# A change to a kernel

A Trainium2 kernel in raw Bass. Each change is traced through the code before it is run; then its result is given, and at the end why.

## The inputs

From the reference program:

~~~python
D_MODEL = 1024
BATCH = 1
SEQ = 512
DEPTH = 1
GDN_HEADS = 8
GDN_HEAD_DIM = 128
GDN_WIDTH = GDN_HEADS * GDN_HEAD_DIM
GDN_CHUNK = 64
CONV_K = 5
DIL_GROUPS = ((128, 1), (512, 4), (2048, 16))
DIL_N_GROUPS = 3
DIL_HEADS_PER_GROUP = 4
DIL_HEADS = DIL_N_GROUPS * DIL_HEADS_PER_GROUP
DIL_HEAD_DIM = 128
DIL_WIDTH = DIL_HEADS * DIL_HEAD_DIM
DIL_OUT_WIDTH = DIL_HEADS_PER_GROUP * DIL_HEAD_DIM
DIL_BLOCK = 64
REL_BUCKETS = 32
REL_MAX_DIST = 1024
D_FF = 4 * D_MODEL
EPS = 1e-6
NEG = -1e30
C_QA = 0
C_KA = C_QA + GDN_WIDTH
C_VA = C_KA + GDN_WIDTH
C_ZA = C_VA + GDN_WIDTH
C_AF = C_ZA + GDN_WIDTH
C_AB = C_AF + GDN_HEADS
C_BF = C_AB + GDN_HEADS
C_BB = C_BF + GDN_HEADS
C_QB = C_BB + GDN_HEADS
C_KB = C_QB + DIL_WIDTH
C_VB = C_KB + DIL_WIDTH
C_GA = C_VB + DIL_WIDTH
C_GB = C_GA + D_MODEL
IN_COLS = C_GB + D_MODEL
GRID_W = 64
HEAD_DIM = 64
RWKV_HEADS = 8
RWKV_WIDTH = RWKV_HEADS * HEAD_DIM
DECAY_RANK = 64
ICLR_RANK = 64
GATE_RANK = 128
NA_HEADS = 8
N_GROUPS = 4
def setup_inputs(seed=0):
    out = dict(first_inputs(seed))
    for name, value in second_inputs(seed + 1).items():
        if name != "x":
            out[name + "_2"] = value
    return out
def setup_inputs(seed=0):
    import zlib
    import numpy as np
    out = dict(_drawn_inputs(seed))
    spreads = {}
    factors = {'norm1_g_2': 5.305,
     'w_up_f_2': 3.574,
     'w_up_b_2': 3.596,
     'k_a_2': 2.777,
     'lnx_g_2': 64.0,
     'lnx_b_2': 64.0,
     'q_gain_2': 25.886,
     'k_gain_2': 27.119,
     'rpb_2': 31.662,
     'b_gate_2': 25.955,
     'norm2_g_2': 11.932,
     'b_router_group_2': 64.0,
     'b_router_expert_2': 28.2,
     'k_k_2': 7.341}
    for name, (base, spread) in spreads.items():
        noise = np.random.default_rng([zlib.crc32(name.encode()), seed]).standard_normal(out[name].shape)
        drawn = base * np.exp(spread * noise) if base else spread * noise
        out[name] = __import__('jax').numpy.asarray(drawn.astype(out[name].dtype))
    for name, factor in factors.items():
        out[name] = (out[name] * factor).astype(out[name].dtype)
    return out
~~~

## The kernel

This version passes the check below. Parts that the changes do not touch are left out, as marked.

~~~python
import math
from contextlib import ExitStack, contextmanager
from collections import namedtuple
import numpy as np
import concourse.bass as bass
from concourse import mybir
F32 = mybir.dt.float32
F32R = mybir.dt.float32r
ALU = mybir.AluOpType
ACT = mybir.ActivationFunctionType
AX = mybir.AxisListType.X
U32 = mybir.dt.uint32
ds = bass.ds
P = 128
T = 512
NT = T // P
D = 1024
KT = D // P
# ... lines 19 to 36 left out
NEXP, NGRP, DE = 32, 4, 256
# ... lines 38 to 92 left out
    return bass.AP(tensor=row.tensor, offset=row.offset, ap=[[0, parts], [1, width]])
# ... lines 94 to 98 left out
    def link(self, ins):
        self.n += 1
        ins.then_inc(self.sem, 1)
        self.eng.wait_ge(self.sem, self.n)
# ... lines 103 to 106 left out
class Phase:
    def __init__(self, nc, name, sems):
        self.nc, self.name, self.names = nc, name, sems
    def __enter__(self):
        self.ctx = ExitStack()
        self.ctx.__enter__()
        self.used = []
        self.s = namedtuple("Semaphores", self.names)(*[self.sem(n) for n in self.names.split()])
        return self
    def sem(self, name):
        self.used.append(self.nc.alloc_semaphore(name=f"{self.name}_{name}"))
        return self.used[-1]
    def sems(self, name, n):
        return [self.sem(f"{name}{i}") for i in range(n)]
    def sb(self, name, shape, dt=F32):
        return self.ctx.enter_context(self.nc.sbuf_tensor(f"{self.name}_{name}", shape, dt))
    def banks(self, n=8):
        return [self.ctx.enter_context(self.nc.psum_tensor(f"{self.name}_bank{i}", [P, 512], F32)) for i in range(n)]
    def block(self):
        return self.ctx.enter_context(self.nc.Block())
    def __exit__(self, *failed):
        if failed[0] is not None:
            return False
        self.ctx.__exit__(None, None, None)
        self.nc.clear_and_free_semaphores(self.used)
        self.nc.all_engine_barrier()
        return False
def norm_phase(nc, G, name, ln_row, first=None, add_row=None, rows_dram=None):
    with Phase(nc, name, "x_in ln_in const_in mean root h_ready turned rows_out chain") as ph:
# ... lines 136 to 139 left out
        bank = ph.banks()
        block = ph.block()
        rows = [r for r in (add_row, ln_row) if r is not None]
# ... lines 143 to 202 left out
def attention_phase(nc, G, w_in, rel_bias, hot, band, lines_dram):
    W9 = 9
    with Phase(nc, "att", "small line_mm lines_ready lines_out toep proj logits logits_taken "
# ... lines 206 to 220 left out
        bank = ph.banks()
# ... lines 222 to 228 left out
        def _(sp):
# ... lines 230 to 241 left out
            with sp.Fori(1, DHG) as i:
                for n in range(W9):
                    col = sp.snap(i * P + cols[n])
                    used = sp.snap(i * W9 + (n + 1 - W9))
# ... lines 246 to 248 left out
        def _(pe):
# ... lines 250 to 262 left out
            def turn(i, rho):
                pe.wait_ge(s.p_ready, i * SIG + (rho + 1))
                pe.wait_ge(s.pt_ready, i * SIG + (rho + 1))
                for j in range(6):
                    ins = pe.transpose(bank[5 + j // 4][:, (j % 4) * P:(j % 4 + 1) * P], L[:, rho, j * P:(j + 1) * P], G.c("ident"))
                ins.then_inc(s.turned, 1)
# ... lines 269 to 298 left out
        def _(act):
            act.sem_inc(s.copied, 3)
            act.sem_inc(s.pt_ready, 1)
            with act.Fori(0, DHG) as i:
# ... lines 303 to 318 left out
                def turn(rho):
                    act.wait_ge(s.turned, i * SIG + (rho + 1))
                    act.activation(PT[:, rho % 2, 0:512], bank[5][:, :], ACT.Copy)
                    act.activation(PT[:, rho % 2, 512:768], bank[6][:, 0:256], ACT.Copy).then_inc(s.pt_ready, 1)
# ... lines 323 to 376 left out
def invert_pe(pe, G, s, NTm, Tm, Wm, Xs, banks, i2, i14, meanwhile=None):
# ... lines 378 to 426 left out
def gdn_phase(nc, G, w_in, dt_row, alog_row, convw, norm_col):
    with Phase(nc, "gdn", "small ab abs_ sc1 sc2 sc3 gd cum cums sm_ready proj cb conv silu sq ssq rn qk kvt tok "
# ... lines 429 to 473 left out
        bank = ph.banks()
# ... lines 475 to 482 left out
        def _(sp):
# ... lines 484 to 490 left out
            with sp.Fori(1, GH) as i:
                for n in range(4):
                    col = sp.snap(i * P + cols[n])
                    used = sp.snap(i * 4 + (n + 1 - 4))
# ... lines 495 to 825 left out
def products(pe, bank, left, right, pairs, start=True, stop=True):
    for n, (l, r) in enumerate(pairs):
        pe.matmul(bank, left(0, l), right(0, r), start=(start and n == 0), stop=False)
        pe.matmul(bank, left(0, l), right(1, r), start=False, stop=False)
        ins = pe.matmul(bank, left(1, l), right(0, r), start=False, stop=(stop and n == len(pairs) - 1))
    return ins
def merge_phase(nc, G, name, w_a, w_b, wg_dram, cols, gate_bias=None):
    ka, kb = w_a.shape[0] // P, w_b.shape[0] // P
    with Phase(nc, name, "h_h h_l high low mm sig part mixed bias_in bias_h") as ph:
        s = ph.s
        a_ready, b_ready, g_ready = (ph.sems(n, 2) for n in ("a_ready", "b_ready", "g_ready"))
# ... lines 837 to 845 left out
        bank = ph.banks()
# ... lines 847 to 901 left out
        def _(act):
# ... lines 903 to 917 left out
            for k in range(KT):
                act.activation(hh[:, k, :], G.hT[:, k, :], ACT.Copy).then_inc(s.h_h, 1)
# ... lines 920 to 933 left out
        def _(dve):
            dve.sem_inc(s.mixed, 2)
            for k in range(KT):
                dve.wait_ge(s.h_h, k + 1)
                dve.tensor_tensor(hl[:, k, :], G.hT[:, k, :], hh[:, k, :], ALU.subtract).then_inc(s.h_l, 1)
            if gate_bias is not None:
                dve.wait_ge(s.bias_in, 16)
            with dve.Fori(0, KT // 2) as i:
                for j in range(2):
                    if gate_bias is not None:
                        dve.wait_ge(s.mixed, i * 2 + (j + 1))
                        dve.tensor_scalar(gbh[:, j:j + 1, :], gb[:, ds(i * 2 + j, 1), :], 1.0, None, ALU.mult).then_inc(s.bias_h, 1)
                for j in range(2):
# ... lines 947 to 950 left out
                    dve.tensor_tensor(G.mT[:, ds(i * 2 + j, 1), :], sg[:, j, 0:1, :], sg[:, j, 1:2, :], ALU.add).then_inc(s.mixed, 1)
def out_phase(nc, G, name, w_out, residual):
    with Phase(nc, name, "w_h w_l m_h m_l done") as ph:
        s = ph.s
        w_ready = ph.sems("w_ready", KT)
# ... lines 956 to 958 left out
        bank = ph.banks()
# ... lines 960 to 983 left out
        def _(pool):
            for k in range(KT):
                pool.wait_ge(s.w_h, k + 1)
                pool.tensor_tensor(ws[:, k, 1], wr[:, k, :], ws[:, k, 0], ALU.subtract).then_inc(s.w_l, 1)
        @block.vector
        def _(dve):
            for k in range(KT):
                dve.wait_ge(s.m_h, k + 1)
                dve.tensor_tensor(ms[:, k, 1], G.mT[:, k, :], ms[:, k, 0], ALU.subtract).then_inc(s.m_l, 1)
# ... lines 993 to 999 left out
def ffn_phase(nc, G, groups, view_up, view_down):
    with Phase(nc, "ff", "up_in down_in up_h up_l down_h down_l h_h h_l up relu square he_h he_l down added zero") as ph:
        s = ph.s
        wu = ph.sb("wu", [P, KT, DE])
        wd = ph.sb("wd", [P, 2, D])
        wus = ph.sb("wus", [P, 2, 2, KT, DE], F32R)
        wds = ph.sb("wds", [P, 2, 2, 2, D], F32R)
        he = ph.sb("he", [P, 2, T])
# ... lines 1008 to 1011 left out
        bank = ph.banks()
        block = ph.block()
        last = groups // 2 - 1
        @block.sync
        def _(sp):
            def load_up(g):
                sp.dma_start(wu[:], view_up(g)).then_inc(s.up_in, 16)
            def load_down(g):
                sp.dma_start(wd[:], view_down(g)).then_inc(s.down_in, 16)
# ... lines 1021 to 1034 left out
        def _(pool):
            def low_up(i, j):
                pool.wait_ge(s.up_h, i * 2 + (j + 1))
                pool.tensor_tensor(wus[:, j, 1], wu[:], wus[:, j, 0], ALU.subtract).then_inc(s.up_l, 1)
            def low_down(i, j):
                pool.wait_ge(s.down_h, i * 2 + (j + 1))
                pool.tensor_tensor(wds[:, j, 1], wd[:], wds[:, j, 0], ALU.subtract).then_inc(s.down_l, 1)
# ... lines 1042 to 1051 left out
        def _(pe):
# ... lines 1053 to 1061 left out
            def down(i, j):
                pe.wait_ge(s.down_l, i * 2 + (j + 1))
                pe.wait_ge(s.he_l, i * 2 + (j + 1))
                for o in range(8):
                    t, half = o // 2, o % 2
                    pe.wait_ge(s.added, (i * 2 + j) * 8 + (o + 1))
                    ins = products(pe, bank[4 + o % 4][:, :], lambda part, f: hes[:, j, part, f, t * P:(t + 1) * P],
                                   lambda part, f: wds[:, j, part, f, half * 512:(half + 1) * 512], [(0, 0), (1, 1)])
                    ins.then_inc(s.down, 1)
# ... lines 1071 to 1080 left out
        def _(act):
            act.sem_inc(s.relu, 4)
# ... lines 1083 to 1088 left out
            def high_down(i, j):
                act.wait_ge(s.down_in, i * 32 + (j * 16 + 16))
                if not (isinstance(i, int) and i == 0):
                    act.wait_ge(s.down, i * 16 + 8 * (j - 1))
                act.activation(wds[:, j, 0], wd[:], ACT.Copy).then_inc(s.down_h, 1)
            def units(i, j):
# ... lines 1095 to 1100 left out
                if not (isinstance(i, int) and i == 0):
                    act.wait_ge(s.down, i * 16 + 8 * (j - 1))
                act.activation(hes[:, j, 0], he[:], ACT.Copy).then_inc(s.he_h, 1)
            for k in range(KT):
                act.activation(hh[:, k, :], G.hT[:, k, :], ACT.Copy).then_inc(s.h_h, 1)
# ... lines 1106 to 1125 left out
        def _(dve):
            dve.sem_inc(s.added, 4)
            for k in range(KT):
                dve.wait_ge(s.h_h, k + 1)
                dve.tensor_tensor(hl[:, k, :], G.hT[:, k, :], hh[:, k, :], ALU.subtract).then_inc(s.h_l, 1)
            dve.memset(G.Y[:], 0.0).then_inc(s.zero, 1)
            dve.wait_ge(s.zero, 1)
            def hidden(i, j):
                for f in range(2):
                    dve.wait_ge(s.relu, (i * 2 + j) * 2 + (f + 1 + 4))
                    if f == 0 and not (isinstance(i, int) and i == 0 and j == 0):
                        dve.wait_ge(s.he_l, i * 2 + j)
                    dve.tensor_tensor(he[:, f, :], rl[:, f, :], rl[:, f, :], ALU.mult).then_inc(s.square, 1)
                dve.wait_ge(s.he_h, i * 2 + (j + 1))
                dve.tensor_tensor(hes[:, j, 1], he[:], hes[:, j, 0], ALU.subtract).then_inc(s.he_l, 1)
            def add(i, j):
                for o in range(8):
                    y = G.Y[:, o // 2, (o % 2) * 512:(o % 2 + 1) * 512]
                    dve.wait_ge(s.down, (i * 2 + j) * 8 + (o + 1))
# ... lines 1145 to 1148 left out
            hidden(0, 1)
            add(0, 0)
            hidden(1, 0)
            add(0, 1)
            with dve.Fori(1, last) as i:
                hidden(i, 1)
                add(i, 0)
                hidden(i + 1, 0)
                add(i, 1)
# ... lines 1158 to 1164 stand in the diff
        s = ph.s
        wr = ph.sb("wr", [P, KT, NR])
        br = ph.sb("br", [P, NR])
        lg = ph.sb("lg", [P, NT, NR])
        w4 = ph.sb("w4", [P, 4, NT, NGRP])
        w32 = ph.sb("w32", [P, 5, NT, NEXP])
        c1 = ph.sb("c1", [P, 10, NT])
# ... lines 1172 to 1182 stand in the diff
        def _(sp):
            sp.dma_start(wr[:], w_router.rearrange("(k p) c -> p k c", p=P)).then_inc(s.ins, 16)
            sp.dma_start(br[:], bcast_rows(b_router, 1, NR)).then_inc(s.ins, 16)
        @block.tensor
        def _(pe):
            pe.wait_ge(s.ins, 32)
            for t in range(NT):
                for k in range(KT):
                    ins = pe.matmul(bank[0][:, t * NR:(t + 1) * NR], G.hT[:, k, t * P:(t + 1) * P], wr[:, k, :],
# ... lines 1192 to 1194 left out
            for t in range(NT):
                for u in range(t + 1):
                    pe.matmul(bank[1][:, t * NEXP:(t + 1) * NEXP], G.c("lt" if u == t else "ones"), both[:, u, :],
                              start=(u == 0), stop=(u == t))
            for u in range(NT):
                ins = pe.matmul(bank[1][:, NT * NEXP:(NT + 1) * NEXP], G.c("ones"), both[:, u, :], start=(u == 0), stop=(u == NT - 1))
# ... lines 1201 to 1207 stand in the diff
        def _(act):
            act.wait_ge(s.dif, 1)
            act.activation(w4[:, 1], w4[:, 1], ACT.Exp).then_inc(s.e1, 1)
            act.wait_ge(s.dif, 2)
            act.activation(c1[:, 6], c1[:, 6], ACT.Exp).then_inc(s.e2, 1)
        @block.vector
        def _(dve):
            c = Chain(dve, s.chain)
            def wide(col, n):
                return col.unsqueeze(2).to_broadcast([P, NT, n])
            def first_max(x, n, value, mask, work):
                index = G.c("idx", 0, n).unsqueeze(1).to_broadcast([P, NT, n])
                c.link(dve.tensor_reduce(value, x, AX, ALU.max))
                c.link(dve.tensor_tensor(work, x, wide(value, n), ALU.is_equal))
# ... lines 1222 to 1227 stand in the diff
            g, e = lg[:, :, 0:NGRP], lg[:, :, NGRP:NR]
            first_max(g, NGRP, c1[:, 0], w4[:, 0], w4[:, 2])
            dve.tensor_tensor(w4[:, 1], g, wide(c1[:, 0], NGRP), ALU.subtract).then_inc(s.dif, 1)
            dve.wait_ge(s.e1, 1)
            c.link(dve.tensor_reduce(c1[:, 1], w4[:, 1], AX, ALU.add))
            c.link(dve.reciprocal(c1[:, 2], c1[:, 1]))
            em, el = w32[:, 0], w32[:, 1]
            for q in range(NGRP):
                ins = dve.tensor_scalar(em[:, :, 8 * q:8 * q + 8], w4[:, 0, :, q:q + 1].to_broadcast([P, NT, 8]), 1.0, None, ALU.mult)
# ... lines 1237 to 1244 left out
            dve.tensor_tensor(c1[:, 6], c1[:, 4], c1[:, 3], ALU.subtract).then_inc(s.dif, 1)
            dve.wait_ge(s.e2, 1)
            c.link(dve.tensor_scalar(c1[:, 7], c1[:, 6], 1.0, None, ALU.add))
            c.link(dve.reciprocal(c1[:, 7], c1[:, 7]))
            c.link(dve.tensor_tensor(weight[:, :, 0], c1[:, 7], c1[:, 2], ALU.mult))
            dve.tensor_tensor(weight[:, :, 1], weight[:, :, 0], c1[:, 6], ALU.mult)
            mk = (w32[:, 2], w32[:, 3])
            dve.tensor_tensor(both[:], mk[0], mk[1], ALU.add).then_inc(s.picked, 1)
# ... lines 1253 to 1264 stand in the diff
                sh = 1 << m
                c.link(dve.tensor_copy(ne[:, dst, 0:sh], ne[:, src, 0:sh]))
                c.link(dve.tensor_tensor(ne[:, dst, sh:NEXP], ne[:, src, sh:NEXP], ne[:, src, 0:NEXP - sh], ALU.add))
                src, dst = dst, src
# ... lines 1269 to 1455 stand in the diff
    with Phase(nc, "fin", "sum out chain") as ph:
        s = ph.s
        got = ph.sems("got", 2 * NT)
        yg = ph.sb("yg", [P, 2 * NT, D])
# ... lines 1460 to 1466 left out
        def _(dve):
            c = Chain(dve, s.chain)
            for m in range(2 * NT):
# ... lines 1470 to 1474 left out
                else:
                    ins.then_inc(s.sum, 1)
        @block.sync
        def _(sp):
            for t in range(NT):
                sp.wait_ge(s.sum, t + 1)
                sp.dma_start(out[0, t * P:(t + 1) * P, :], G.X[:, t, :]).then_inc(s.out, 16)
            sp.wait_ge(s.out, 16 * NT)
def grid_attention_phase(nc, G, w_in, rpb, gains, pad_dram):
    with Phase(nc, "na", "rpb_in zeroed padded pad_out toep small proj copied sqd ssq rn qk pn logits taken negmax expd "
               "p_ready turned pt out out_taken bias_ready chain achain") as ph:
        s = ph.s
        w_ready = ph.sems("w_ready", 3)
# ... lines 1488 to 1500 left out
        bank = ph.banks()
# ... lines 1502 to 1505 left out
        def _(sp):
# ... lines 1507 to 1514 left out
            for h in range(8):
                for half in range(2):
                    src = bass.AP(tensor=pad_dram.tensor, offset=pad_dram.offset + (h * 15 + 1 - half) * 127,
                                  ap=[[1, 64], [127, 14], [1, 64]])
                    sp.dma_start(bias[64 * half:64 * half + 64, h], src).then_inc(s.toep, 16)
            with sp.Fori(1, 4) as i:
                for n in range(3):
                    col = sp.snap(i * P + cols[n])
                    used = sp.snap(i * 3 + (n + 1 - 3))
                    sp.wait_ge(s.proj, used)
                    sp.dma_start(wr[:, n], wv[:, :, ds(col, P)]).then_inc(w_ready[n], 16)
        @block.tensor
        def _(pe):
            with pe.Fori(0, 4) as i:
# ... lines 1529 to 1550 left out
                def turn(m):
                    pe.wait_ge(s.p_ready, i * 8 + (m + 1))
                    pe.wait_ge(s.pt, i * 8 + (m + 1))
                    for n in range(NT):
                        ins = pe.transpose(bank[5 + 2 * (m % 2)][:, n * P:(n + 1) * P], L[:, m % 4, n * P:(n + 1) * P], G.c("ident"))
                    ins.then_inc(s.turned, 1)
# ... lines 1557 to 1576 left out
        def _(act):
            c = Chain(act, s.achain)
            act.sem_inc(s.copied, 3)
            act.sem_inc(s.pt, 2)
            with act.Fori(0, 4) as i:
# ... lines 1582 to 1598 left out
                def turn(m):
                    act.wait_ge(s.turned, i * 8 + (m + 1))
                    act.activation(PT[:, m % 2, :], bank[5 + 2 * (m % 2)][:, :], ACT.Copy).then_inc(s.pt, 1)
# ... lines 1602 to 1608 left out
        def _(dve):
            c = Chain(dve, s.chain)
            dve.sem_inc(s.taken, 4)
            dve.sem_inc(s.out_taken, 1)
# ... lines 1613 to 1619 left out
            with dve.Fori(0, 4) as i:
# ... lines 1621 to 1628 left out
                def masked(m):
                    e, t, r = m // 4, m % 4, m % 4
                    if m >= 4:
                        dve.wait_ge(s.turned, i * 8 + (m - 3))
# ... lines 1633 to 1654 left out
def rwkv_pre_phase(nc, G, w_in, A, lw, af, gg):
    HR = 64
    with Phase(nc, "rp", "proj cb shifted act_done up lw_added out_done ins chain") as ph:
        s = ph.s
        w_ready = ph.sems("w_ready", 3)
# ... lines 1660 to 1668 left out
        bank = ph.banks()
# ... lines 1670 to 1740 left out
def rwkv_phase(nc, G, w_in, A, lw, af, gg):
    HR = 64
    with Phase(nc, "rw", "small proj cb shifted lwp cum cs ex sc kkp sq ssq rn feat ft tok gram nt x xs yz tw "
# ... lines 1744 to 1768 left out
        bank = ph.banks()
# ... lines 1770 to 1785 left out
        def _(sp):
# ... lines 1787 to 1790 left out
            with sp.Fori(1, 4) as i:
                for n in range(3):
                    col = sp.snap(i * P + n * RW)
                    used = sp.snap(i * 3 + (n + 1 - 3))
# ... lines 1795 to 1799 left out
        def _(pe):
            with pe.Fori(0, 4) as i:
# ... lines 1802 to 1827 left out
                for m, (ty, e, d) in enumerate(grams):
                    if m < 8 and m >= 3:
                        pe.wait_ge(s.tok, i * 5 + (m - 2))
# ... lines 1831 to 1884 left out
        def _(act):
            c = Chain(act, s.achain)
            with act.Fori(0, 4) as i:
# ... lines 1888 to 1902 left out
                for m in range(5):
                    act.wait_ge(s.feat, i * 5 + (m + 1))
                    dst = tk[:, m // 2, m % 2] if m < 4 else vtok[:]
                    act.activation(dst, four(bank[3 + m]), ACT.Copy).then_inc(s.tok, 1)
# ... lines 1907 to 1919 left out
        def _(dve):
            c = Chain(dve, s.chain)
            dve.sem_inc(s.fin, 1)
# ... lines 1923 to 1928 left out
            with dve.Fori(0, 4) as i:
# ... lines 1930 to 1934 left out
                for d in range(2):
                    dve.tensor_scalar(lwp[:, d], lw[:, d, :, ds(i * P, P)], -DECAY, None, ALU.mult).then_inc(s.lwp, 1)
# ... lines 1937 to 1945 left out
                for d in range(2):
# ... lines 1947 to 1954 left out
                    dve.tensor_tensor(ms[:, 3, d, :], ms[:, 1, d, :], ms[:, 0, d, :], ALU.subtract).then_inc(s.cs, 1)
# ... lines 1956 to 2010 left out
                dve.tensor_tensor(G.oaT[:, ds(i, 1), :], ysb[:].unsqueeze(1), gg[:, ds(i, 1), :], ALU.mult).then_inc(s.fin, 1)
# ... lines 2012 to 2044 left out
@contextmanager
def branches(nc, G, n):
    with nc.sbuf_tensor(f"oaT{n}", [P, KT, T], F32) as G.oaT, nc.sbuf_tensor(f"obT{n}", [P, NT, T], F32) as G.obT:
        yield
def build(nc, A, out):
# ... lines 2050 to 2056 stand in the diff
        G.X = ctx.enter_context(nc.sbuf_tensor("X", [P, NT, D], F32))
        G.hT = ctx.enter_context(nc.sbuf_tensor("hT", [P, KT, T], F32))
        G.c = lambda n, a=0, b=None: G.const[:, CC[n][0] + a:CC[n][0] + (CC[n][1] if b is None else b)]
        G.eps = ctx.enter_context(nc.sbuf_tensor("eps", [P, 4], F32))
        G.Y = ctx.enter_context(nc.sbuf_tensor("Y", [P, NT, D], F32))
        G.mT = G.Y[:].rearrange("p t (a c) -> p (t a) c", a=2)
        norm_phase(nc, G, "n1", A.ln_mix_pre, (A.x, A.const))
# ... lines 2064 to 2073 left out
        w_in2 = A.w_in_2[0]
        with branches(nc, G, 2):
            grid_attention_phase(nc, G, w_in2, A.rpb[0], A.gains, pad_dram)
            with nc.sbuf_tensor("af", [P, 2, 4, T], F32) as af:
                lw = G.Y[:].rearrange("p t d -> p (t d)").rearrange("p (d n c) -> p d n c", d=2, n=NT)
                gg = G.oaT[:, NT:2 * NT]
                rwkv_pre_phase(nc, G, w_in2, A, lw, af, gg)
                rwkv_phase(nc, G, w_in2, A, lw, af, gg)
# ... lines 2082 to 2094 stand in the diff
def group_of(view, g):
    return view[g] if isinstance(g, int) else view[ds(g, 1)].rearrange("a p k c -> p (a k) c")
def kernel(**inputs):
    import concourse.bacc as _bacc
    from concourse import mybir as _mybir
# ... lines 2100 to 2113 left out
~~~

## The check

Each version is built for the chip and then run in the instruction-level simulator with its race detector on. The run must end, and the outputs must be finite and agree with the reference within bounds. A version can fail by a data race, a semaphore race, a deadlock, NaN or inf, wrong values, a read of memory that it has not written, or a refusal by the build. The simulator fills memory that was never written with NaN and refuses most reads of bytes that still belong to an earlier tile.

## Change 1, to the kernel above

~~~diff
--- before.py
+++ after.py
@@ -1158,7 +1158,10 @@
             hidden(last, 1)
             add(last, 0)
             add(last, 1)
-SLOTS = 40
+HALF = 64
+OVER = 16
+PAIRS = (NEXP + OVER) // 2
+MORE = 7
 def router_phase(nc, G, w_router, b_router, rows, expert, place, weight):
     NR = NGRP + NEXP
     with Phase(nc, "rt", "ins mm dif e1 e2 picked counted sel listed chain") as ph:
@@ -1172,11 +1175,17 @@
         both = ph.sb("both", [P, NT, NEXP])
         cnt = ph.sb("cnt", [P, NT, NEXP])
         ne = ph.sb("ne", [P, 6, NEXP])
-        pos = ph.sb("pos", [P, 6, 2, NT])
+        pos = ph.sb("pos", [P, 8, 2, NT])
+        steps = ph.sb("steps", [P, 2, MORE])
+        seven = ph.sb("seven", [P, NEXP, MORE])
+        seven2 = ph.sb("seven2", [P, 2 * NT, MORE])
         R1 = ph.sb("R1", [P, 2, NT, P])
-        S1 = ph.sb("S1", [P, 2, NT, SLOTS])
-        past = ph.sb("past", [P, SLOTS, NEXP])
-        es = ph.sb("es", [P, SLOTS])
+        S1 = ph.sb("S1", [P, 2, NT, PAIRS])
+        past = ph.sb("past", [P, OVER, NEXP])
+        es = ph.sb("es", [P, OVER])
+        twice = ph.sb("twice", [P, PAIRS])
+        S2 = ph.sb("S2", [P, 2 * NT, PAIRS])
+        odd = ph.sb("odd", [P, 2 * NT, PAIRS])
         bank = ph.banks(3)
         block = ph.block()
         @block.sync
@@ -1201,7 +1210,7 @@
             ins.then_inc(s.counted, 1)
             pe.wait_ge(s.sel, 1)
             for m in range(2 * NT):
-                ins = pe.matmul(bank[2][:, 0:SLOTS], R1[:, m // NT, m % NT, :], S1[:, m // NT, m % NT, :],
+                ins = pe.matmul(bank[2][:, 0:PAIRS], R1[:, m // NT, m % NT, :], S1[:, m // NT, m % NT, :],
                                 start=(m == 0), stop=(m == 2 * NT - 1))
             ins.then_inc(s.listed, 1)
         @block.scalar
@@ -1222,6 +1231,9 @@
                 c.link(dve.tensor_tensor(work, work, index, ALU.mult))
                 c.link(dve.tensor_reduce(c1[:, 9], work, AX, ALU.max))
                 c.link(dve.tensor_tensor(mask, work, wide(c1[:, 9], n), ALU.is_equal))
+            dve.tensor_scalar(steps[:, 0], G.c("iota", 0, MORE), float(HALF), float(HALF), ALU.mult, ALU.add)
+            dve.tensor_scalar(steps[:, 1], G.c("iota", 0, MORE), float(HALF), float(HALF + 1), ALU.mult, ALU.add)
+            c.link(dve.tensor_scalar(twice[:], G.c("iota", 0, PAIRS), 2.0, None, ALU.mult))
             dve.wait_ge(s.mm, 1)
             c.link(dve.tensor_tensor(lg[:], bank[0][:, 0:NT * NR].rearrange("p (t c) -> p t c", t=NT),
                                      br[:].unsqueeze(1).to_broadcast([P, NT, NR]), ALU.add))
@@ -1253,12 +1265,9 @@
             dve.wait_ge(s.counted, 1)
             c.link(dve.tensor_copy(cnt[:], bank[1][:, 0:NT * NEXP].rearrange("p (t e) -> p t e", t=NT)))
             c.link(dve.tensor_copy(ne[:, 0], bank[1][:, NT * NEXP:(NT + 1) * NEXP]))
-            def steps(out, x, first, n, spare):
-                c.link(dve.tensor_scalar(out, x, float(first), None, ALU.is_ge))
-                for m in range(1, n):
-                    c.link(dve.tensor_scalar(spare, x, float(first + P * m), None, ALU.is_ge))
-                    c.link(dve.tensor_tensor(out, out, spare, ALU.add))
-            steps(ne[:, 1], ne[:, 0], 1, NT, ne[:, 2])
+            c.link(dve.tensor_tensor(seven[:], ne[:, 0].unsqueeze(2).to_broadcast([P, NEXP, MORE]),
+                                     steps[:, 1].unsqueeze(1).to_broadcast([P, NEXP, MORE]), ALU.is_ge))
+            c.link(dve.tensor_reduce(ne[:, 1], seven[:], AX, ALU.add))
             c.link(dve.tensor_copy(ne[:, 3], ne[:, 1]))
             src, dst = 3, 4
             for m in range(5):
@@ -1269,187 +1278,208 @@
             last = ne[:, src]
             c.link(dve.tensor_tensor(ne[:, 5], last, ne[:, 1], ALU.subtract))
             for q in range(2):
-                for what, table in ((0, cnt[:]), (1, ne[:, 5].unsqueeze(1).to_broadcast([P, NT, NEXP]))):
+                for what, table in ((0, cnt[:]), (1, ne[:, 5].unsqueeze(1).to_broadcast([P, NT, NEXP])),
+                                    (6, G.c("iota", 0, NEXP).unsqueeze(1).to_broadcast([P, NT, NEXP]))):
                     c.link(dve.tensor_tensor(w32[:, 4], mk[q], table, ALU.mult))
                     c.link(dve.tensor_reduce(pos[:, what, q, :], w32[:, 4], AX, ALU.add))
-            steps(pos[:, 2], pos[:, 0], P, NT - 1, pos[:, 5])
-            c.link(dve.tensor_tensor(pos[:, 3], pos[:, 1], pos[:, 2], ALU.add))
-            c.link(dve.scalar_tensor_tensor(pos[:, 4], pos[:, 2], -float(P), pos[:, 0], ALU.mult, ALU.add))
-            c.link(dve.scalar_tensor_tensor(pos[:, 5], pos[:, 3], float(P), pos[:, 4], ALU.mult, ALU.add))
-            dve.tensor_copy(place[:].rearrange("p t q -> p q t"), pos[:, 5])
+            at = pos[:, 0].rearrange("p q t -> p (q t)")
+            c.link(dve.tensor_tensor(seven2[:], at.unsqueeze(2).to_broadcast([P, 2 * NT, MORE]),
+                                     steps[:, 0].unsqueeze(1).to_broadcast([P, 2 * NT, MORE]), ALU.is_ge))
+            c.link(dve.tensor_reduce(pos[:, 2].rearrange("p q t -> p (q t)"), seven2[:], AX, ALU.add))
+            c.link(dve.scalar_tensor_tensor(pos[:, 4], pos[:, 2], -float(HALF), pos[:, 0], ALU.mult, ALU.add))
+            c.link(dve.tensor_scalar(pos[:, 3], pos[:, 2], 1.0, None, ALU.is_ge))
+            c.link(dve.tensor_tensor(pos[:, 5], pos[:, 1], pos[:, 2], ALU.add))
+            c.link(dve.tensor_scalar(pos[:, 5], pos[:, 5], float(NEXP - 1), None, ALU.add))
+            c.link(dve.tensor_tensor(pos[:, 5], pos[:, 5], pos[:, 6], ALU.subtract))
+            c.link(dve.tensor_tensor(pos[:, 5], pos[:, 5], pos[:, 3], ALU.mult))
+            c.link(dve.tensor_tensor(pos[:, 5], pos[:, 5], pos[:, 6], ALU.add))
+            c.link(dve.scalar_tensor_tensor(pos[:, 3], pos[:, 5], float(HALF), pos[:, 4], ALU.mult, ALU.add))
+            dve.tensor_copy(place[:].rearrange("p t q -> p q t"), pos[:, 3])
+            c.link(dve.tensor_tensor(S2[:], pos[:, 5].rearrange("p q t -> p (q t)").unsqueeze(2).to_broadcast([P, 2 * NT, PAIRS]),
+                                     twice[:].unsqueeze(1).to_broadcast([P, 2 * NT, PAIRS]), ALU.subtract))
+            s1 = S1[:].rearrange("p q t c -> p (q t) c")
+            c.link(dve.tensor_scalar(odd[:], S2[:], 1.0, None, ALU.is_equal))
+            c.link(dve.tensor_scalar(s1, S2[:], 0.0, None, ALU.is_equal))
+            c.link(dve.tensor_tensor(s1, s1, odd[:], ALU.add))
+            c.link(dve.tensor_reduce(pos[:, 7].rearrange("p q t -> p (q t)"), odd[:], AX, ALU.add))
+            c.link(dve.scalar_tensor_tensor(pos[:, 4], pos[:, 7], float(HALF), pos[:, 4], ALU.mult, ALU.add))
             for q in range(2):
                 for t in range(NT):
-                    dve.tensor_scalar(R1[:, q, t, :], G.c("iota"), pos[:, 4, q, t:t + 1], G.c("tok", t, t + 1), ALU.is_equal, ALU.mult)
-                    ins = dve.tensor_scalar(S1[:, q, t, :], G.c("iota", 0, SLOTS), pos[:, 3, q, t:t + 1], None, ALU.is_equal)
+                    ins = dve.tensor_scalar(R1[:, q, t, :], G.c("iota"), pos[:, 4, q, t:t + 1], G.c("tok", t, t + 1), ALU.is_equal, ALU.mult)
             ins.then_inc(s.sel, 1)
-            c.link(dve.tensor_tensor(past[:], last.unsqueeze(1).to_broadcast([P, SLOTS, NEXP]),
-                                     G.c("iota", 0, SLOTS).unsqueeze(2).to_broadcast([P, SLOTS, NEXP]), ALU.is_le))
+            c.link(dve.tensor_tensor(past[:], last.unsqueeze(1).to_broadcast([P, OVER, NEXP]),
+                                     G.c("iota", 0, OVER).unsqueeze(2).to_broadcast([P, OVER, NEXP]), ALU.is_le))
             c.link(dve.tensor_reduce(es[:], past[:], AX, ALU.add))
-            c.link(dve.tensor_scalar(expert[:], es[:], float(NEXP - 1), None, ALU.min))
+            dve.tensor_scalar(expert[:, 0:OVER], es[:], float(NEXP - 1), None, ALU.min)
+            dve.tensor_scalar(expert[:, OVER:2 * OVER], es[:], float(NEXP), None, ALU.is_lt)
             dve.wait_ge(s.listed, 1)
-            dve.tensor_copy(rows[:], bank[2][:, 0:SLOTS])
+            dve.tensor_copy(rows[:], bank[2][:, 0:PAIRS])
 def moe_phase(nc, G, w_gate, w_up, w_down, rows, expert, rows_dram, y_dram):
     with Phase(nc, "moe", "turned hg_in act_s hid turned2 heT gu down stored y0 y1") as ph:
         s = ph.s
-        gu_ready, dn_ready, h_in, y_out = (ph.sems(n, 2) for n in ("gu_ready", "dn_ready", "h_in", "y_out"))
-        wgu = ph.sb("wgu", [P, 2, KT, 2 * DE])
-        wd = ph.sb("wd", [P, 2, 2, D])
-        hg = ph.sb("hg", [P, 2, D])
-        hgT = ph.sb("hgT", [P, 2, KT, P])
-        sl = ph.sb("sl", [P, 2, DE])
-        he = ph.sb("he", [P, 2, DE])
-        heT = ph.sb("heT", [P, 2, 2, P])
-        yo = ph.sb("yo", [P, 2, D])
+        g_ready, u_ready, dn_ready = (ph.sems(n, 6) for n in ("g_ready", "u_ready", "dn_ready"))
+        h_in, y_out = (ph.sems(n, 2) for n in ("h_in", "y_out"))
+        wgu = ph.sb("wgu", [P, 3, 2, 2, KT * DE])
+        wd = ph.sb("wd", [P, 3, 2, 2, D])
         bank = ph.banks()
         block = ph.block()
-        HALF = SLOTS // 2
+        hT, Y = G.hT[:].rearrange("p k t -> p (k t)"), G.Y[:].rearrange("p t d -> p (t d)")
+        hg = hT[:, 0:2 * D].rearrange("p (j d) -> p j d", j=2)
+        sl, he = (hT[:, 2 * D + n * 2 * DE:2 * D + (n + 1) * 2 * DE].rearrange("p (j f) -> p j f", j=2) for n in range(2))
+        heT = hT[:, 2 * D + 4 * DE:2 * D + 6 * DE].rearrange("p (j f c) -> p j f c", j=2, f=2)
+        hgT = Y[:, 0:2 * D].rearrange("p (j k c) -> p j k c", j=2, k=KT)
+        yo = Y[:, 2 * D:4 * D].rearrange("p (j d) -> p j d", j=2)
+        pair_of = [q // 3 * 2 + q % 3 if q % 3 < 2 else NEXP // 2 + q // 3 for q in range(PAIRS)]
+        buf_of = [pair % 2 if pair < NEXP // 2 else 2 for pair in pair_of]
+        use_of = [sum(buf_of[r] == buf_of[q] for r in range(q)) for q in range(PAIRS)]
+        before = [max([r for r in range(q) if buf_of[r] == buf_of[q]], default=None) for q in range(PAIRS)]
         @block.sync
         def _(sp):
-            def load(slot, j, gu_used, dn_used):
-                e = sp.value_load(expert[0:1, ds(slot, 1)] if not isinstance(slot, int) else expert[0:1, slot:slot + 1],
-                                  min_val=0, max_val=NEXP - 1)
-                if gu_used is not None:
-                    sp.wait_ge(s.gu, gu_used)
-                sp.dma_start(wgu[:, j, :, 0:DE], one_of(w_gate, e)).then_inc(gu_ready[j], 16)
-                sp.dma_start(wgu[:, j, :, DE:2 * DE], one_of(w_up, e)).then_inc(gu_ready[j], 16)
-                if dn_used is not None:
-                    sp.wait_ge(s.down, dn_used)
-                sp.dma_start(wd[:, j], one_of(w_down, e)).then_inc(dn_ready[j], 16)
-            load(0, 0, None, None)
-            load(1, 1, None, None)
-            with sp.Fori(1, HALF) as i:
-                for j in range(2):
-                    load(sp.snap(i * 2 + j), j, sp.snap(i * 2 + (j - 1)), sp.snap(i * 4 + 2 * (j - 1)))
+            for q in range(PAIRS):
+                b, pair, was = buf_of[q], pair_of[q], before[q]
+                for e in range(2):
+                    if pair < NEXP // 2:
+                        views, skip = [w[2 * pair + e] for w in (w_gate, w_up, w_down)], {}
+                    else:
+                        slot = 2 * (pair - NEXP // 2) + e
+                        x = sp.value_load(expert[0:1, slot:slot + 1], min_val=0, max_val=NEXP - 1)
+                        used = sp.value_load(expert[0:1, OVER + slot:OVER + slot + 1], min_val=0, max_val=1)
+                        views = [w[ds(x, 1)].rearrange("a p k -> p (a k)") for w in (w_gate, w_up)]
+                        views.append(one_of(w_down, x))
+                        skip = dict(cond=used)
+                    if was is not None and e == 0:
+                        sp.wait_ge(s.gu, was + 1)
+                    sp.dma_start(wgu[:, b, e, 0], views[0], **skip).then_inc(g_ready[2 * b + e], 16)
+                    sp.dma_start(wgu[:, b, e, 1], views[1], **skip).then_inc(u_ready[2 * b + e], 16)
+                    if was is not None and e == 0:
+                        sp.wait_ge(s.down, 2 * (was + 1))
+                    sp.dma_start(wd[:, b, e], views[2], **skip).then_inc(dn_ready[2 * b + e], 16)
         @block.gpsimd
         def _(pool):
-            for slot in range(SLOTS):
-                j = slot % 2
-                if slot >= 2:
-                    pool.wait_ge(s.turned, 2 * (slot - 1))
-                pool.indirect_dma_start(hg[:, j, :], None, rows_dram, bass.IndirectOffsetOnAxis(rows[:, slot:slot + 1], 0)
+            for q in range(PAIRS):
+                j = q % 2
+                if q >= 2:
+                    pool.wait_ge(s.turned, 2 * (q - 1))
+                pool.indirect_dma_start(hg[:, j, :], None, rows_dram, bass.IndirectOffsetOnAxis(rows[:, pair_of[q]:pair_of[q] + 1], 0)
                                         ).then_inc(h_in[j], 16)
         @block.tensor
         def _(pe):
-            def turn(i, j):
-                pe.wait_ge(h_in[j], i * 16 + 16)
+            def turn(q):
+                j = q % 2
+                pe.wait_ge(h_in[j], q // 2 * 16 + 16)
                 for half in range(2):
-                    pe.wait_ge(s.act_s, (i * 2 + j) * 2 + half + 1)
+                    if q or half:
+                        pe.wait_ge(s.act_s, q * 2 + half - 1)
                     for k in range(4):
                         kk = 4 * half + k
                         ins = pe.transpose(bank[half][:, k * P:(k + 1) * P], hg[:, j].rearrange("p (c k) -> p k c", k=KT)[:, kk], G.c("ident"))
                     ins.then_inc(s.turned, 1)
-            def gate_up(i, j):
-                pe.wait_ge(gu_ready[j], i * 32 + 32)
-                pe.wait_ge(s.act_s, (i * 2 + j) * 2 + 4)
-                pe.wait_ge(s.hid, i * 2 + (j + 1))
+            def gate_up(q):
+                j, b = q % 2, buf_of[q]
+                for e in range(2):
+                    pe.wait_ge(g_ready[2 * b + e], 16 * use_of[q] + 16)
+                    pe.wait_ge(u_ready[2 * b + e], 16 * use_of[q] + 16)
+                pe.wait_ge(s.act_s, q * 2 + 2)
+                if q >= 2:
+                    pe.wait_ge(s.hid, q - 1)
+                w = wgu[:, b].rearrange("p e m (k f) -> p e k m f", k=KT)
                 for k in range(KT):
-                    ins = pe.matmul(bank[2 + j][:, :], hgT[:, j, k, :], wgu[:, j, k, :], start=(k == 0), stop=(k == KT - 1))
+                    for e in range(2):
+                        half = slice(e * HALF, (e + 1) * HALF)
+                        ins = pe.matmul(bank[2 + j][half, :], hgT[:, j, k, half], w[:, e, k], start=(k == 0), stop=(k == KT - 1))
                 ins.then_inc(s.gu, 1)
-            def turn_hidden(i, j):
-                pe.wait_ge(s.hid, i * 2 + (j + 3))
-                pe.wait_ge(s.heT, i * 2 + (j + 1))
+            def turn_hidden(q):
+                j = q % 2
+                pe.wait_ge(s.hid, q + 1)
+                if q:
+                    pe.wait_ge(s.heT, q)
                 for f in range(2):
                     ins = pe.transpose(bank[4][:, f * P:(f + 1) * P], he[:, j, f * P:(f + 1) * P], G.c("ident"))
                 ins.then_inc(s.turned2, 1)
-            def down(i, j):
-                pe.wait_ge(dn_ready[j], i * 16 + 16)
-                pe.wait_ge(s.heT, i * 2 + (j + 2))
+            def down(q):
+                j, b = q % 2, buf_of[q]
+                for e in range(2):
+                    pe.wait_ge(dn_ready[2 * b + e], 16 * use_of[q] + 16)
+                pe.wait_ge(s.heT, q + 1)
                 for half in range(2):
-                    pe.wait_ge(s.y0 if half == 0 else s.y1, i * 2 + (j + 1))
+                    if q:
+                        pe.wait_ge(s.y0 if half == 0 else s.y1, q)
                     for f in range(2):
-                        ins = pe.matmul(bank[5 + half][:, :], heT[:, j, f, :], wd[:, j, f, half * 512:(half + 1) * 512],
-                                        start=(f == 0), stop=(f == 1))
+                        for e in range(2):
+                            r = slice(e * HALF, (e + 1) * HALF)
+                            ins = pe.matmul(bank[5 + half][r, :], heT[:, j, f, r], wd[:, b, e, f, half * 512:(half + 1) * 512],
+                                            start=(f == 0), stop=(f == 1))
                     ins.then_inc(s.down, 1)
-            def body(i, more):
-                gate_up(i, 1)
-                turn_hidden(i, 0)
-                if more:
-                    turn(i + 1, 0)
-                down(i, 0)
-                if more:
-                    gate_up(i + 1, 0)
-                turn_hidden(i, 1)
-                if more:
-                    turn(i + 1, 1)
-                down(i, 1)
-            turn(0, 0)
-            gate_up(0, 0)
-            turn(0, 1)
-            with pe.Fori(0, HALF - 1) as i:
-                body(i, True)
-            body(HALF - 1, False)
+            turn(0)
+            gate_up(0)
+            turn(1)
+            for q in range(PAIRS):
+                if q + 1 < PAIRS:
+                    gate_up(q + 1)
+                turn_hidden(q)
+                if q + 2 < PAIRS:
+                    turn(q + 2)
+                down(q)
         @block.scalar
         def _(act):
-            act.sem_inc(s.act_s, 2)
-            act.sem_inc(s.y0, 1)
-            def rows_in(i, j):
+            def rows_in(q):
+                j = q % 2
                 for half in range(2):
-                    act.wait_ge(s.turned, (i * 2 + j) * 2 + (half + 1))
-                    if half == 0:
-                        act.wait_ge(s.gu, i * 2 + (j - 1)) if not (isinstance(i, int) and i == 0) else None
+                    act.wait_ge(s.turned, q * 2 + (half + 1))
+                    if half == 0 and q >= 2:
+                        act.wait_ge(s.gu, q - 1)
                     act.activation(hgT[:, j, 4 * half:4 * half + 4, :], four(bank[half]), ACT.Copy).then_inc(s.act_s, 1)
-            def silu(i, j):
-                act.wait_ge(s.gu, i * 2 + (j + 1))
+            def silu(q):
+                j = q % 2
+                act.wait_ge(s.gu, q + 1)
+                if q >= 2:
+                    act.wait_ge(s.hid, q - 1)
                 act.activation(sl[:, j, :], bank[2 + j][:, 0:DE], ACT.Silu).then_inc(s.hg_in, 1)
-            def take(i, j):
-                act.wait_ge(s.down, (i * 2 + j) * 2 + 1)
-                act.wait_ge(y_out[j], i * 16) if not (isinstance(i, int) and i == 0) else None
+            def take(q):
+                j = q % 2
+                act.wait_ge(s.down, q * 2 + 1)
+                if q >= 2:
+                    act.wait_ge(y_out[j], q // 2 * 16)
                 act.activation(yo[:, j, 0:512], bank[5][:, :], ACT.Copy).then_inc(s.y0, 1)
-                act.wait_ge(s.y0, i * 2 + (j + 2))
-                act.wait_ge(s.y1, i * 2 + (j + 2))
-                if isinstance(i, int):
-                    act.dma_start(y_dram[(2 * i + j) * P:(2 * i + j + 1) * P, :], yo[:, j, :]).then_inc(y_out[j], 16)
-                else:
-                    act.dma_start(y_dram[ds(act.snap(i * (2 * P) + j * P), P), :], yo[:, j, :]).then_inc(y_out[j], 16)
-            def body(i, more, first=False):
-                silu(i, 1)
-                if more:
-                    rows_in(i + 1, 0)
-                take(i, 0)
-                if more:
-                    silu(i + 1, 0)
-                    rows_in(i + 1, 1)
-                take(i, 1)
-            rows_in(0, 0)
-            silu(0, 0)
-            rows_in(0, 1)
-            body(0, True)
-            with act.Fori(1, HALF - 1) as i:
-                body(i, True)
-            body(HALF - 1, False)
+                act.wait_ge(s.y0, q + 1)
+                act.wait_ge(s.y1, q + 1)
+                act.dma_start(y_dram[pair_of[q] * P:(pair_of[q] + 1) * P, :], yo[:, j, :]).then_inc(y_out[j], 16)
+            rows_in(0)
+            silu(0)
+            rows_in(1)
+            for q in range(PAIRS):
+                if q + 1 < PAIRS:
+                    silu(q + 1)
+                if q + 2 < PAIRS:
+                    rows_in(q + 2)
+                take(q)
             for j in range(2):
-                act.wait_ge(y_out[j], 16 * HALF)
+                act.wait_ge(y_out[j], 16 * (PAIRS // 2))
         @block.vector
         def _(dve):
-            dve.sem_inc(s.hid, 2)
-            dve.sem_inc(s.heT, 1)
-            dve.sem_inc(s.y1, 1)
-            def hidden(i, j):
-                dve.wait_ge(s.hg_in, i * 2 + (j + 1))
-                if not (isinstance(i, int) and i == 0):
-                    dve.wait_ge(s.turned2, i * 2 + (j - 1))
+            def hidden(q):
+                j = q % 2
+                dve.wait_ge(s.hg_in, q + 1)
+                if q >= 2:
+                    dve.wait_ge(s.turned2, q - 1)
                 dve.tensor_tensor(he[:, j, :], sl[:, j, :], bank[2 + j][:, DE:2 * DE], ALU.mult).then_inc(s.hid, 1)
-            def take_hidden(i, j):
-                dve.wait_ge(s.turned2, i * 2 + (j + 1))
-                dve.tensor_copy(heT[:, j].rearrange("p f c -> p (f c)"), bank[4][:, 0:2 * P]).then_inc(s.heT, 1)
-            def take(i, j):
-                dve.wait_ge(s.down, (i * 2 + j) * 2 + 2)
-                if not (isinstance(i, int) and i == 0):
-                    dve.wait_ge(y_out[j], i * 16)
+            def take_hidden(q):
+                dve.wait_ge(s.turned2, q + 1)
+                if q >= 2:
+                    dve.wait_ge(s.down, 2 * (q - 1))
+                dve.tensor_copy(heT[:, q % 2].rearrange("p f c -> p (f c)"), bank[4][:, 0:2 * P]).then_inc(s.heT, 1)
+            def take(q):
+                j = q % 2
+                dve.wait_ge(s.down, q * 2 + 2)
+                if q >= 2:
+                    dve.wait_ge(y_out[j], q // 2 * 16)
                 dve.tensor_copy(yo[:, j, 512:D], bank[6][:, :]).then_inc(s.y1, 1)
-            def body(i, more):
-                hidden(i, 1)
-                take_hidden(i, 0)
-                take(i, 0)
-                if more:
-                    hidden(i + 1, 0)
-                take_hidden(i, 1)
-                take(i, 1)
-            hidden(0, 0)
-            body(0, True)
-            with dve.Fori(1, HALF - 1) as i:
-                body(i, True)
-            body(HALF - 1, False)
+            hidden(0)
+            for q in range(PAIRS):
+                if q + 1 < PAIRS:
+                    hidden(q + 1)
+                take_hidden(q)
+                take(q)
 def one_of(view, e):
     return view[ds(e, 1)].rearrange("a p k c -> p (a k) c")
 def final_phase(nc, G, place, weight, y_dram, out):
@@ -2050,7 +2080,7 @@
     lines_dram = nc.dram_tensor("bias_lines", (4, LINES * (LINE + 1)), F32, kind="Internal").ap()
     pad_dram = nc.dram_tensor("rpb_padded", (120, 127), F32, kind="Internal").ap()
     rows_dram = nc.dram_tensor("token_rows", (T, D), F32, kind="Internal").ap()
-    y_dram = nc.dram_tensor("expert_rows", (SLOTS * P, D), F32, kind="Internal").ap()
+    y_dram = nc.dram_tensor("expert_rows", (PAIRS * P, D), F32, kind="Internal").ap()
     with ExitStack() as ctx:
         G = Shared()
         G.const = ctx.enter_context(nc.sbuf_tensor("const", [P, NCONST], F32))
@@ -2082,13 +2112,13 @@
             merge_phase(nc, G, "m2", A.w_o_rwkv[0], A.w_o_na[0], w_in2, (N_GA, N_GB), A.gate_bias)
         out_phase(nc, G, "o2", A.w_out_2[0], True)
         norm_phase(nc, G, "n4", A.norm2_g, rows_dram=rows_dram)
-        rows = ctx.enter_context(nc.sbuf_tensor("rows", [P, SLOTS], U32))
-        expert = ctx.enter_context(nc.sbuf_tensor("expert", [P, SLOTS], U32))
+        rows = ctx.enter_context(nc.sbuf_tensor("rows", [P, PAIRS], U32))
+        expert = ctx.enter_context(nc.sbuf_tensor("expert", [P, 2 * OVER], U32))
         place = ctx.enter_context(nc.sbuf_tensor("place", [P, NT, 2], U32))
         weight = ctx.enter_context(nc.sbuf_tensor("weight", [P, NT, 2], F32))
         router_phase(nc, G, A.w_router, A.b_router, rows, expert, place, weight)
-        wge = A.w_gate_e[0].rearrange("e (p k) f -> e p k f", p=P)
-        wue = A.w_up_e[0].rearrange("e (p k) f -> e p k f", p=P)
+        wge = A.w_gate_e[0].rearrange("e (p k) f -> e p (k f)", p=P)
+        wue = A.w_up_e[0].rearrange("e (p k) f -> e p (k f)", p=P)
         wde = A.w_down_e[0].rearrange("e (f p) d -> e p f d", p=P)
         moe_phase(nc, G, wge, wue, wde, rows, expert, rows_dram, y_dram)
         final_phase(nc, G, place, weight, y_dram, out)
~~~

### Trace

1. Hunks in order.
- Constants: `HALF`=64, `OVER`=16, `PAIRS`=24, `MORE`=7.
- Router buffers: `pos` gets 8 rows; new `steps`, `seven`, `seven2`, `twice`, `S2`, `odd`; `S1`, `past`, `es` resized.
- List matmul writes `bank[2][:, 0:24]`.
- DVE writes `steps` and `twice`.
- Overflow counts per expert via `seven`.
- Slot arithmetic, `S1` by pair, `R1` with odd offset, `expert` holds ids and used flags.
- `moe_phase`: three weight buffers, six semaphores per kind, staging aliased on `G.hT` and `G.Y`, unrolled loops, `cond=used` DMAs, 64-partition matmuls, pre-increments removed.
- `y_dram`, `rows`, `expert` shapes; `wge`, `wue` views.

2. SBUF space in `moe_phase`, per partition. `wgu` is 3·2·2·2048·4 = 98304 bytes. `wd` is 3·2·2·1024·4 = 49152 bytes. Together 147456. `X`, `hT`, `Y` add 49152, giving 196608. `eps` 16, `rows` 96, `expert` 128, `place` 32 and `weight` 32 give 196912. The Trainium skill, page "SBUF — State Buffer", puts the usable size near 208 KiB, 212992 bytes. About 16 KB remain for `const`, whose width `NCONST` is left out. The printed sum fits.

3. Router ordering on DVE. `steps` is written without a link, but the next instruction, `c.link(... twice ...)`, waits, and many links follow before `seven` reads it. `place` is copied from `pos[:, 3]` after a link, and nothing rewrites `pos[:, 3]`. `R1` reads `pos[:, 4]` after the linked last write. `s1` is linked before `s.sel` fires on the final `R1` write. Both `expert` writes read `es` after its linked reduce and write disjoint columns. Every reader here has a wait in front.

4. Slot arithmetic. `steps[:, 1]` is 65, 129, ..., 449. An expert with n tokens gets ceil(n/64)−1 overflow slots. The sum over experts is at most 1024/64 − small, under 16. A token at position 70 of expert 5 with offset 0: `pos[:, 2]`=1, `pos[:, 4]`=6, `pos[:, 3]`=1, slot = (0+1+31−5)·1+5 = 32. `place` = 32·64+6 = 2054, which is pair 16, row 6. `S2`=0 at column 16, so `odd` sums to 0. Slot 33 gives `S2`=1 at column 16, row offset 64. Consistent with `y_dram[pair_of[q]*P...]`.

5. Maps. `pair_of` = 0,1,16,2,3,17,...,14,15,23. `buf_of` = 0,1,2 repeating. `use_of[q]` = q//3 and `before[q]` = q−3. Buffer 2 serves only the overflow pairs 16 to 23.

6. SP waits. At q=3, `s.gu >= 1` means `gate_up(0)` is finished with buffer 0, and `s.down >= 2` means both halves of `down(0)`. At q=23: `gu >= 21`, `down >= 42`, both from q=20. Each semaphore carries one DMA per use, and the next use waits on the consumer. Counts match `16*use_of+16`.

7. `s.act_s` after removing the pre-increment of 2. The old wait was `2q+half+1` with offset 2, so `2q+half−1` real copies; the new wait is the same. `turn(0)` half 1 waits for 0, harmless. `turn(1)` half 0 waits 1, the copy out of `bank[0]`. `gate_up(q)` waits `2q+2`, both copies of q. `bank[2+j]` reuse waits `hid >= q−1`, and `hidden` itself follows `silu` through `hg_in`. Closed.

8. Remaining pipeline. `turn_hidden(q)` waits `hid >= q+1` and `heT >= q`. `down(q)` waits `heT >= q+1` and `y0`/`y1 >= q`. `take` waits `y_out[j] >= q//2*16`, ending at 192 for 12 stores. PE order at q=0: `gate_up(1)`, `turn_hidden(0)`, `turn(2)`, `down(0)`. ACT order: `silu(1)`, `rows_in(2)`, `take(0)`. `take(0)` waits `y1 >= 1`, which DVE gives after `hidden(1)`, `take_hidden(0)`; these need only `silu(1)` and `turn_hidden(0)`, both earlier. `gate_up(3)` needs SP's q=3 loads, whose `wd` part waits `down >= 2`, from the q=0 trip. No cycle appears.

9. Two groups per bank. `e`=0 writes partitions 0–63 and `e`=1 writes 64–127, each with its own `start`. The Trainium skill, page "PSUM — Partial Sum Buffer", says a first matmul clears bits only in the quadrants it writes, and groups in different quadrants are independent. Both operands start at SBUF partition 0, so these are column tiles, which may share a bank. The moving operand `w[:, e, k]` is 2×256 = 512 columns, one bank.

10. Aliases. `hg`, `sl`, `he`, `heT` cover `hT` columns 0–2048, 2048–2560, 2560–3072, 3072–3584, disjoint. `hgT` and `yo` split `Y`. Each is written before its first read, after the phase barrier. The body of `final_phase` is partly left out; the printed lines do not read `G.hT` or `G.Y`.

11. Who writes buffer 2? Only the DMAs with `cond=used`. `used` is `es < 32`, which holds for overflow slot s only when s < total overflow count. The average load is 1024/32 = 32 tokens per expert, against a base slot of 64. The router biases are scaled by 64 and 28.2, so routing may be skewed, and the total depends on the data.
- q=2 handles slots 0 and 1. `gate_up(2)` reads `wgu[:, 2]` for both `e`, unconditionally, and `down(2)` reads `wd[:, 2]`.
- Total 0: both halves are skipped, and nothing has written buffer 2.
- Total 1: `e`=1 is skipped on its first use and on all later ones.
- Total 2 or more: both halves are loaded at q=2, and later skips leave old finite weights whose output rows `place` never names.
No memset or unconditional load covers buffer 2.

12. How skewed is the routing? The original bias scale is left out. With a group bias multiplied by 64, one or two groups plausibly take most tokens. One group of 8 experts with 1024 picks averages 128 each, giving a total of at least 8. Two groups average 64 each and with the expert bias still overflow several times. A total of 2 or more is the likelier case, which closes the unwritten read for this data but not by any line.

13. Semaphores under a skip. PE waits `g_ready[4+e]` for `16*use_of+16` on every use. The total is at most 15, so slot 15 at q=23 is always skipped: this case is certain. If a skipped DMA posted no increment, `gate_up(23)` or an earlier one would wait for ever. The Trainium skill does not say what a conditional DMA does with its semaphore, nor whether `cond` is accepted. The step stays open on builder behaviour.

14. Registers. Each overflow slot makes two `value_load` calls on SP in straight-line code, 32 in all, plus derived addresses. The register budget is not printed, so no finding follows.

15. Weighing. Waits, counts, slot arithmetic, PSUM groups and printed space all close. Three risks remain: a build refusal over `cond`, registers or `const` space, met first; a hang on skipped DMAs; an unwritten read of buffer 2 when the overflow total is below 2. None is shown certain by the printed lines. The riskiest new access is `gate_up(2)` reading `wgu[:, 2]`, covered by `sp.dma_start(wgu[:, b, e, 0], views[0], **skip)` when two overflow slots are used, which the scaled biases favour. The forecast is a pass, with moderate confidence.

Verdict before the run: it passes the check (chance of passing: 57 in 100).

### Result

The version read memory that it had not written, or went out of bounds.

~~~text
RuntimeError: Attempt to read data for sbuf tensor moe_wgu (id: 182) accessed memory that's potentially conflicting with
  - o2_ws (line 122, 
~~~

## Trying a fix

Step 11 found this fault. The message, cut after `line 122`, names `moe_wgu` as read and `o2_ws` as the earlier owner: with fewer than two overflow slots, skipped DMAs leave buffer 2 unwritten. The repair must initialise it, and `wd[:, 2]`, before loads and reads.

~~~diff
--- before.py
+++ after.py
@@ -1316,5 +1316,5 @@
             dve.tensor_copy(rows[:], bank[2][:, 0:PAIRS])
 def moe_phase(nc, G, w_gate, w_up, w_down, rows, expert, rows_dram, y_dram):
-    with Phase(nc, "moe", "turned hg_in act_s hid turned2 heT gu down stored y0 y1") as ph:
+    with Phase(nc, "moe", "turned hg_in act_s hid turned2 heT gu down stored y0 y1 zero") as ph:
         s = ph.s
         g_ready, u_ready, dn_ready = (ph.sems(n, 6) for n in ("g_ready", "u_ready", "dn_ready"))
@@ -1338,4 +1338,6 @@
             for q in range(PAIRS):
                 b, pair, was = buf_of[q], pair_of[q], before[q]
+                if q == 2:
+                    sp.wait_ge(s.zero, 2)
                 for e in range(2):
                     if pair < NEXP // 2:
@@ -1376,4 +1378,6 @@
                     ins.then_inc(s.turned, 1)
             def gate_up(q):
+                if q == 2:
+                    pe.wait_ge(s.zero, 2)
                 j, b = q % 2, buf_of[q]
                 for e in range(2):
@@ -1458,4 +1462,6 @@
         @block.vector
         def _(dve):
+            dve.memset(wgu[:, 2], 0.0).then_inc(s.zero, 1)
+            dve.memset(wd[:, 2], 0.0).then_inc(s.zero, 1)
             def hidden(q):
                 j = q % 2
~~~

Both tensors of buffer 2 now hold zeros before SP issues its q=2 loads and before PE first reads them, whether a load runs or is skipped. DVE waits on nothing before the two memsets, so `zero` reaches 2 without a cycle, and no SBUF is added. A skipped DMA evidently posts its count if the reported read was at q=2. The hidden risks are the race detector's view of skipped loads and wrong values later. Chance of passing: 84 in 100.

The patched version passed the check.

The run confirms that clearing `wgu[:, 2]` and `wd[:, 2]` suffices for the check; the patched version was not run on a chip. It cures the fault and keeps the conditional loads. SP's loads from q=2 on can no longer start before both memsets end, and `hidden(0)` follows them on DVE. Pool could hold the memsets instead. The PE wait is likely spare beside the `g_ready` and `u_ready` waits.

## Why change 1 failed

The rule that decides is the checker's: it refuses most reads of bytes that still belong to an earlier tile. A load under `cond=used` counts as a write only when the condition holds, while `gate_up(q)` and `down(q)` read both `e` unconditionally. Before the change every slot was loaded unconditionally, with the expert clamped to `NEXP - 1`, so no buffer was read unwritten.

Harm on a chip is unclear. Results from stale weights go to rows that `place` never names. With a total of 1, though, they share a `pe.transpose` of `he` with live rows, and whether non-finite values would spread there is not settled.

The trace in hindsight. Step 11 found the fault: "No memset or unconditional load covers buffer 2." Step 12 then set it aside: "A total of 2 or more is the likelier case, which closes the unwritten read for this data but not by any line." It assumed that the factors 64.0 and 28.2 skew the routing, though a factor alone gives no size of bias. If a load whose condition holds counts as a write, the message implies a total below 2, because otherwise both halves of buffer 2 are loaded at q=2.

The printed figures pointed the other way: 1024 picks over 32 experts average 32, half of `HALF`. Step 15 named the `**skip` load as cover for `gate_up(2)`, but a write under `cond=used` covers an unconditional read only when the condition holds. Step 15 called this the riskiest new access and still forecast a pass; that risk should have decided the verdict.

Steps 13 and 14 were left open. The patched version keeps `cond=used`, the `value_load` calls and the `16 * use_of[q] + 16` waits, so neither is a fault under this check. The sums in steps 2, 4 and 6 recount correctly, except that in step 4 the formula gives −1 for an expert with no tokens, while the code gives it 0 overflow slots. The bound of 15 still holds.

To carry over. When a change makes a buffer's loads conditional, as with `cond=used`, while its readers stay unconditional, run the first use with the condition false and look for an unconditional write ordered before the read. A guess about the data does not close that check.
